# A change to a kernel

A Trainium2 kernel in raw Bass. Each change is traced through the code before it is run; then its result is given, and at the end why.

## The inputs

From the reference program:

~~~python
D_MODEL = 1024
BATCH = 1
SEQ = 512
DEPTH = 2
N_MIXERS = 2
SSM_GROUP = 16
SSM_GROUPS = D_MODEL // SSM_GROUP
SSM_STATE = 64
CONV_WIDTH = 3
FFN_HIDDEN = ((8 * D_MODEL + 3 * 256 - 1) // (3 * 256)) * 256
N_SSM_LAYERS = (DEPTH + 1) // 2
N_CONV_LAYERS = DEPTH // 2
RMS_EPS = 1e-6
DT_MIN = 1e-3
DT_MAX = 1e-1
N_ATTN_LAYERS = (DEPTH + 1) // 2
N_HGRN_LAYERS = DEPTH // 2
ATTN_HEAD_DIM = 64
ATTN_HEADS = D_MODEL // ATTN_HEAD_DIM
DILATED_PATTERNS = ((128, 1), (512, 4), (2048, 16))
N_GROUPS = len(DILATED_PATTERNS)
ROPE_THETA = 10000.0
HGRN_EXPAND = 128
HGRN_HEADS = D_MODEL // HGRN_EXPAND
HGRN_DK = HGRN_EXPAND
HGRN_DV = D_MODEL // HGRN_HEADS
HGRN_CHUNK = 64
D_FF = 4 * D_MODEL
LN_EPS = 1e-5
DEEPNORM_ALPHA = (2 * DEPTH) ** 0.25
DEEPNORM_BETA = (8 * DEPTH) ** -0.25
F32 = jnp.float32
_drawn_inputs = setup_inputs
def setup_inputs(seed=0):
    out = dict(first_inputs(seed))
    for name, value in second_inputs(seed + 1).items():
        if name != "x":
            out[name + "_2"] = value
    return out
def setup_inputs(seed=0):
    import zlib
    import numpy as np
    out = dict(_drawn_inputs(seed))
    spreads = {}
    factors = {'norm1_g': 4.498,
     'norm2_g': 6.319,
     'b_ada': 2.91,
     'ssm_a_re': 64.0,
     'ssm_a_im': 47.384,
     'ssm_log_step': 55.64,
     'ssm_b_re': 64.0,
     'ssm_b_im': 64.0,
     'ssm_c_re': 64.0,
     'ssm_c_im': 64.0,
     'final_g': 2.819,
     'hgrn_norm_g_2': 24.077,
     'lb_logits_2': 8.0}
    for name, (base, spread) in spreads.items():
        noise = np.random.default_rng([zlib.crc32(name.encode()), seed]).standard_normal(out[name].shape)
        drawn = base * np.exp(spread * noise) if base else spread * noise
        out[name] = __import__('jax').numpy.asarray(drawn.astype(out[name].dtype))
    for name, factor in factors.items():
        out[name] = (out[name] * factor).astype(out[name].dtype)
    return out
~~~

## The kernel

This version passes the check below. Parts that the changes do not touch are left out, as marked.

~~~python
import itertools
import math
from contextlib import ExitStack
import numpy as np
from concourse import mybir
from concourse.alu_op_type import AluOpType as ALU
F32 = mybir.dt.float32
F32R = mybir.dt.float32r
BF16 = mybir.dt.bfloat16
I32 = mybir.dt.int32
ACT = mybir.ActivationFunctionType
AX = mybir.AxisListType
P = 128
D = 1024
T = 512
KT = D // P
HALF = 4 * 512
# ... lines 18 to 20 left out
CL = 8
NC_S5 = T // CL
# ... lines 23 to 25 left out
N_ADA_PE = 8
# ... lines 27 to 61 left out
    before = 0 if n == 1 else 10 + 12 * (n - 2)
# ... lines 63 to 67 left out
    before = 0 if n == 1 else 7 + 9 * (n - 2)
# ... lines 69 to 85 left out
def build(nc, xT, xU, cT, cC, adap, adaw, bada, norms, s5a, s5bc, s5d, wstream, convw, lnp, hgn, lbl,
          rot, masks, hmask, consts, jsel, gsel, out):
    with ExitStack() as ctx:
        masks = masks.bitcast(BF16)
        def sem(name):
            return ctx.enter_context(nc.semaphore(name))
# ... lines 92 to 95 left out
        ident, ones_d, ones_h = cst[:, 0:P], cst[:, P:2 * P], cst[:, 2 * P:3 * P]
        MODS = sb("MODS", [P, 96])
        NRM = sb("NRM", [P, 5, KT])
# ... lines 99 to 103 left out
        S5D = sb("S5D", [P, KT])
        sq = sb("sq", [P, 2, T])
        Rn = sb("Rn", [P, T])
        land = ExitStack()
        ada_land = [sb("ada_land" + str(i), [P, HALF], c=land) for i in range(4)]
# ... lines 109 to 111 left out
        raw = sb("raw", [P, 2, HALF])
        PS = ctx.enter_context(nc.psum_tensor("PS", [P, 8, 512], F32))
# ... lines 114 to 121 left out
        AB_U = sb("AB_U", [P, 8, 16], c=s5)
        S5A = sb("S5A", [P, 3, 32], c=s5)
        BM = sb("BM", [P, 2, 64], c=s5)
        prmi = sb("prmi", [P, 32], I32, c=s5)
        XU = sb("XU", [P, 64, NC_S5], c=s5)
# ... lines 127 to 129 left out
        bada_s = sb("bada_s", [P, 48], c=s5)
        cs = sb("cs", [P, KT], c=s5)
        csb = sb("csb", [P, KT, 32], c=s5)
        arow = sb("arow", [P, T], c=s5)
# ... lines 134 to 136 left out
        GS = sb("GS", [P, P + 8], c=s5)
        ABg = sb("ABg", [P, 8, 16], c=s5)
        JS = sb("JS", [1, 8, P], c=s5)
        prm = sb("prm", [P, 24, 32], c=s5)
        AP_ = sb("AP_", [P, 2, 9, 32], c=s5)
        QP = sb("QP", [P, 2, 8, 32], c=s5)
        AB_f = sb("AB_f", [P, 2, KT], c=s5)
# ... lines 144 to 146 left out
        U_s = sb("U_s", [P, 2, 8, NC_S5], c=s5)
        rt = sb("rt", [P, 2, 4 * NC_S5], c=s5)
        Xin = sb("Xin", [P, 2, 4, NC_S5 + 1], c=s5)
# ... lines 150 to 155 left out
        Wh = sb("Wh", [P, 2, 2 * HALF], F32R, c=ws)
        Wl = sb("Wl", [P, 2, 2 * HALF], F32R, c=ws)
# ... lines 158 to 174 left out
        swp = (mu, Rn)
# ... lines 176 to 195 left out
        Hr = (Rn, HS1)
        Hon = tmp[:, 3, :]
        HV = sb("HV", [P, 4, 256], c=hg)
        SS = sb("SS", [P, 7, P], c=hg)
        hg.close()
        cv = ExitStack()
        CVb = sb("CVb", [P, 2 + T], c=cv)
        adab = sb("adab", [P, 2, HALF], c=cv)
# ... lines 204 to 210 stand in the diff
        x_in = sem("x_in")
        xu_in, xu2_in = sem("xu_in"), sem("xu2_in")
        late_in = sem("late_in")
        raw_in = [sem("raw_in0"), sem("raw_in1")]
        ada2_in = [sem("ada2_in0"), sem("ada2_in1")]
# ... lines 216 to 222 left out
        v_ord = sem("v_ord")
# ... lines 224 to 241 left out
            def step(self, ins):
                ins.then_inc(self.s, 1)
                self.n += 1
            def sync(self):
                self.eng.wait_ge(self.s, self.n)
            def link(self, ins):
                self.step(ins)
                self.sync()
        s5_s = {n: sem("s5_" + n) for n in (
            "fir", "mods", "cact", "ab", "sel", "rn", "ru", "abu", "tab", "e", "f", "tr", "ftc", "kx", "kf", "inc",
            "xin", "inter", "yi", "y", "gh", "gl", "xr", "us", "xu", "u", "f1", "row", "col", "rnp", "bb", "nc", "prm_a", "prm_v", "rot1")}
# ... lines 253 to 278 left out
        def w_part(w, wa, p, h, n):
            if P_ATTN <= p < P_ATTNO:
                return wa[p % 2][:, h * n:(h + 1) * n]
            return w[:, p % 2, h * HALF:h * HALF + n]
# ... lines 283 to 319 left out
        def qcoef(t, c):
            return QP[:, c, :, 4 * t:4 * t + 4].rearrange("p j (i o) -> p i j o", o=1).broadcast_to([P, 4, 8, 16])
        QPP = PS[:, 0, 0:384].rearrange("p (c j i) -> p c j i", c=2, j=8)
        def qcoef_ps(t, c):
            return QPP[:, c, :, 4 * t - 8:4 * t - 4].rearrange("p j (i o) -> p i j o", o=1).broadcast_to([P, 4, 8, 16])
        def bmat(t, c):
            return BC[:, c, 4 * t:4 * t + 4, :].rearrange("p i (o h) -> p i o h", o=1).broadcast_to([P, 4, 8, 16])
# ... lines 327 to 332 left out
        def twice(a):
            return a.rearrange("p (o n) -> p o n", o=1).broadcast_to([P, 2, H2])
# ... lines 335 to 338 left out
        def _(sp):
            sp.dma_start(S5A[:, :, :], s5a).then_inc(s5a_in, 16)
            sp.dma_start(cs[:, :], cC).then_inc(c_in, 16)
            sp.dma_start(X[:, :, :], xT).then_inc(x_in, 16)
            sp.dma_start(cst[:, 0:3 * P], consts[:, :]).then_inc(cst_in, 16)
# ... lines 344 to 358 stand in the diff
            def load(p, widths):
                for h in range(2):
                    if isinstance(p, int) and p == 0:
                        sp.wait_ge(ada_pe, N_ADA_PE - 1 + h)
                    else:
                        sp.wait_ge(split_l, 2 * p - 1 + h)
                    sp.dma_start(raw[:, h, 0:widths[h]], wstream[p][:, h * HALF:h * HALF + widths[h]]).then_inc(raw_in[h], 16)
            def load_run(first, end):
                with sp.Fori(0, end - first) as i:
# ... lines 368 to 380 left out
            sp.wait_ge(hid_l, HID["C"])
            for dst, src in ((ROT[:, :, :], rot[:, :, :]), (MK[:, :, :], masks[:, :, :])):
                sp.dma_start(dst, src).then_inc(late_in, 16)
            load_run(P_ATTN + 2, P_ATTNO)
            load_run(P_ATTNO, P_FFN_C + 2)
            sp.wait_ge(nm_x, tiles_done(5, 7, 1))
            for dst, src in ((HM[:, :, :], hmask[:, 0:4 * P].rearrange("p (r k) -> p r k", r=4)), (RST[:, :], hmask[:, 4 * P:4 * P + T])):
                sp.dma_start(dst, src).then_inc(late_in, 16)
# ... lines 389 to 392 left out
            sp.wait_ge(nm_l, normed_done(8, 7, 0))
            sp.dma_start(out[:, :, half(0)], X[:, :, half(0)]).then_inc(out_done, 16)
            for k in range(0, KT, 2):
                if k < 6:
                    sp.wait_ge(nm_l, normed_done(8, k + 1, 1))
                else:
                    sp.wait_ge(nm_y, 2)
                sp.dma_start(out[:, k:k + 2, half(1)], X[:, k:k + 2, half(1)]).then_inc(out_done, 16)
            sp.wait_ge(out_done, 16 * 5)
        @block.tensor
        def _(pe):
# ... lines 404 to 412 left out
                    mm(PS[:, b + 1, c], ones_d, X[:, KT - 1, c], start=False, stop=True).then_inc(nm_mean, 1)
                pe.wait_ge(nm_sq, squares_done(n, 7, h))
                mm(PS[:, b, c], ones_d, sq[:, 1, c], start=False, stop=True).then_inc(nm_mm, 1)
            pe.wait_ge(cst_in, 16)
            for k in range(KT):
# ... lines 418 to 444 stand in the diff
                    pe.wait_ge(s5_s["ftc"], 2 * t + c)
                for i in range(4):
                    last = nc.tensor.transpose(PS[:, 1, i * P:(i + 1) * P], Ft[:, t % 2, c, i, :, :].rearrange("p j h -> p (j h)"), ident)
                last.then_inc(s5_s["tr"], 1)
            def s5_lags(t):
# ... lines 450 to 454 left out
                for c in range(2):
                    for e in range(2):
                        r = slice(64 * e, 64 * e + 64)
                        mm(PS[r, 3, 0:64], Bb[r, b, c, :], first[c][r, 4 * t:4 * t + 4, :].rearrange("p i h -> p (i h)"),
                           start=c == 0, stop=c == 1, skip_group_check=True)
                pe.wait_ge(s5_s["e"], t + 1)
                for c in range(2):
                    for e in range(2):
                        r = slice(64 * e, 64 * e + 64)
                        last = mm(PS[r, 3, 64:], Bb[r, b, c, :], Et[r, b, c, 0:7, :, :].rearrange("p l i h -> p (l i h)"),
                                  start=c == 0, stop=c == 1, skip_group_check=True)
                last.then_inc(s5_s["kx"], 1)
            def s5_increments(t):
# ... lines 468 to 473 left out
                    for c in range(2):
                        for e in range(2):
                            last = mm(PS[64 * e:64 * e + 64, 4, c * 256 + i * 64:c * 256 + i * 64 + 64],
                                      FT[:, c, i, 64 * e:64 * e + 64], U_s[:, b, 4 * e + i, :], start=True, stop=True)
# ... lines 478 to 492 stand in the diff
                if t:
                    pe.wait_ge(s5_s["yi"], t)
                for i in range(4):
                    for c in range(2):
                        for e in range(2):
                            r = slice(64 * e, 64 * e + 64)
                            last = mm(PS[r, 5, i * P:(i + 1) * P], Xin[r, c, i, 0:NC_S5], Et[r, b, c, :, i, :], start=c == 0, stop=c == 1)
                last.then_inc(s5_s["inter"], 1)
                if t + 1 < KT:
                    s5_increments(t + 1)
                pe.wait_ge(s5_s["kf"], t + 1)
# ... lines 504 to 509 stand in the diff
                    for e in range(2):
                        r = slice(64 * e, 64 * e + 64)
                        last = mm(yp[r, :, l:CL], Kf[r, l, :], uv[r, :, 0:CL - l], start=l == 0, stop=False, skip_group_check=True)
                last.then_inc(s5_s["fir"], 1)
                pe.wait_ge(s5_s["yi"], t + 1)
                for j in range(CL):
                    for e in range(2):
                        r = slice(64 * e, 64 * e + 64)
                        last = mm(yp[r, :, j], Yi[r, j, :, :].rearrange("p g h -> p (g h)"), ident[r, 64 * e:64 * e + 64],
                                  start=False, stop=j == CL - 1, skip_group_check=True)
# ... lines 520 to 525 left out
            def product(p, s, kt, nt, xh, xl, by_k=False, ready=None, lead=4):
                wait_pair(p)
                w = nt * P
                def one(k, m):
                    if ready is not None and m == 0:
                        ready(k)
                    c0 = (k // 4) * HALF + (k % 4) * w + m * P
# ... lines 533 to 549 left out
            def first_product(p, nt, n, lead):
                wait_pair(p)
                s, w = p % 2, nt * P
                def one(k, m, c):
                    c0 = (k // 4) * HALF + (k % 4) * w + m * P
# ... lines 555 to 949 left out
            for i in range(2):
                mm(centred(i), ones_d, twice(nv[:, 0, c]), start=True, stop=False)
                mm(centred(i), ident, X[:, 4 + 2 * i:6 + 2 * i, c], start=False, stop=True).then_inc(nm_ctr, 1)
        @block.scalar
        def _(act):
# ... lines 955 to 968 left out
            def rsqrt_estimate(n, h):
# ... lines 970 to 972 left out
                A(Rn[:, c], nv[:, 1, c], ACT.Exp, scale=-0.5).then_inc(nm_r0, 1)
            def split(p, widths):
                s = p % 2
                for h in range(2):
                    act.wait_ge(raw_in[h], 16 * (2 + p + 1))
                    if h == 0 and p >= 2:
                        act.wait_ge(acc_ready, 4 * (p - 1))
                    nc.scalar.copy(w_high(p, h, widths[h]), raw[:, h, 0:widths[h]]).then_inc(split_h, 1)
            def split_half(p, h):
                act.wait_ge(raw_in[h], 16 * (2 + p + 1))
# ... lines 983 to 987 left out
                nc.scalar.copy(w_high(p, h, w), raw[:, h, 0:w]).then_inc(split_h, 1)
# ... lines 989 to 994 left out
            def normed(n, h, ks, shift):
                c = half(h)
                for k in ks:
                    act.wait_ge(nm_t, normed_done(n, k, h))
                    if shift is None:
                        nc.scalar.copy(class_half(Hh[:, k, :], h), X[:, k, c].rearrange("p (n r) -> p n r", r=4)).then_inc(nm_h, 1)
                        continue
                    t = tmp[:, k % 4, c]
                    if n == 8:
                        if h and k >= 4:
                            t = centred(0)[:, k - 4, :]
                        A(X[:, k, c], t, ACT.Identity, bias=shift(k), scale=LNP[:, 6, k:k + 1]).then_inc(nm_l, 1)
                        continue
                    A(Hh[:, k, c], t, ACT.Identity, bias=shift(k)).then_inc(nm_h, 1)
                    if n in LN_INDEX:
                        A(X[:, k, c], t, ACT.Identity, bias=shift(k)).then_inc(nm_xb, 1)
            def norm(n, shift=None):
# ... lines 1012 to 1014 left out
                if n == 2:
                    act.wait_ge(s5_s["mods"], 2)
# ... lines 1017 to 1039 left out
            A(csb[:, :, :], cs[:, :].rearrange("p (k o) -> p k o", o=1).broadcast_to([P, KT, 32]), ACT.Silu).then_inc(s5_s["cact"], 1)
# ... lines 1041 to 1044 left out
            A(PS[:, 0, 0:224], PH[:, :, :].rearrange("p k i -> p (k i)"), ACT.Sin).then_inc(s5_s["prm_a"], 1)
            A(SH[:, :, :], PH[:, :, :], ACT.Sin, scale=0.5).then_inc(s5_s["prm_a"], 1)
            nc.scalar.preload_act_table_set("natural_log_exp_and_others")
            squares(0, range(2, KT))
            act.wait_ge(nm_v, 1)
# ... lines 1050 to 1063 stand in the diff
                for c in range(2):
                    act.wait_ge(s5_s["tr"], 2 * t + c + 1)
                    nc.scalar.copy(FT[:, c, :, :].rearrange("p i s -> p (i s)"), PS[:, 1, :]).then_inc(s5_s["ftc"], 1)
                if t >= 2:
                    act.wait_ge(s5_s["kx"], t - 1)
                nc.scalar.copy(Bb[:, t % 2].rearrange("p c (i h) -> p c i h", i=4), Ft[:, t % 2, :, :, 0, :]).then_inc(s5_s["bb"], 1)
            def s5_u(t):
# ... lines 1071 to 1078 stand in the diff
                last.then_inc(s5_s["u"], 1)
# ... lines 1080 to 1085 stand in the diff
                    s5_ft(t + 1)
                act.wait_ge(s5_s["inter"], t + 1)
                if t:
                    act.wait_ge(s5_s["y"], t)
                nc.scalar.copy(Yi[:, :, :, :].rearrange("p j g h -> p g j h"),
# ... lines 1091 to 1093 left out
                if t + 2 < KT:
                    s5_uu(t + 2)
                act.wait_ge(s5_s["y"], t + 1)
                o.link(A(PS[:, 7, :], PS[:, 7, :], ACT.Gelu_apprx_tanh))
                nc.scalar.copy(Gh[:, t, :], PS[:, 7, :]).then_inc(s5_s["gh"], 1)
# ... lines 1099 to 1129 left out
            act.wait_ge(s5_s["mods"], 1)
# ... lines 1131 to 1147 left out
            def up_pair(p, func, g0, nt):
# ... lines 1149 to 1157 left out
                for m in range(nt):
                    t = hc[1] + m
                    act.wait_ge(hid_f, 10 + t + 1)
                    nc.scalar.copy(Gh[:, g0 + m, :], tmp[:, t % 4, :]).then_inc(hid_h, 1)
# ... lines 1162 to 1176 left out
            for j in range(8):
# ... lines 1178 to 1186 left out
                nc.scalar.copy(Gh[:, j, :], tmp[:, 3, :]).then_inc(hid_h, 1)
# ... lines 1188 to 1205 left out
            def attn_exp(un, r):
                for h in range(2):
                    act.wait_ge(at_s["max"], 8 * un + 2 * r + h + 1)
                    j = 2 * (r % 2) + h
                    A(Pr[h][:, :], Pr[h][:, :], ACT.Exp, bias=sm[:, 0, j:j + 1], scale=-1.0, accum_out=sm[:, 1, j:j + 1]).then_inc(at_s["p"], 1)
            def attn_pt(un, r):
                for h in range(2):
# ... lines 1213 to 1215 left out
                    nc.scalar.copy(PT[h][:, :], PS[:, 4 + h, :]).then_inc(at_s["ptc"], 1)
            def attn_v0t(un):
# ... lines 1218 to 1220 left out
                for f in range(2):
                    nc.scalar.copy(by_block(V0T, f), by_class2(PS[:, attn_bank(un, 6), :], f)).then_inc(at_s["v0t"], 1)
            def attn_v12(un, i):
# ... lines 1224 to 1226 left out
                nc.scalar.copy(V12[:, 2 * i - 14:2 * i - 12, :].rearrange("p r e -> p (r e)"), PS[:, attn_bank(un, i), :]).then_inc(at_s["v"], 1)
            def attn_v0(un):
                for i, lo, hi in ((9, 0, 4), (10, 4, 6)):
                    act.wait_ge(at_s["v0x"], 2 * un + i - 8)
                    nc.scalar.copy(V0[:, lo:hi, :].rearrange("p j e -> p (j e)"), PS[:, attn_bank(un, i), 0:(hi - lo) * P]).then_inc(at_s["v0"], 1)
# ... lines 1232 to 1306 left out
            def hg_copy_values(un):
# ... lines 1308 to 1312 left out
                nc.scalar.copy(HV[:, :, :], PS[:, bank:bank + 2, :].rearrange("p b (r e) -> p (b r) e", r=2)).then_inc(hg_s["v"], 1)
            def hg_core(un, p2, p3):
                for h in range(2):
# ... lines 1316 to 1318 left out
                    nc.scalar.copy(HkT[h][:, :], PS[:, HB[un][h] + 1, :]).then_inc(hg_s["ktc"], 1)
                split_next(p2)
                for h in range(2):
# ... lines 1322 to 1324 left out
                    nc.scalar.copy(Hkd[h][:, :], PS[:, HO[un][h], :]).then_inc(hg_s["oc"], 1)
# ... lines 1326 to 1330 left out
                for h in range(2):
# ... lines 1332 to 1336 left out
                    nc.scalar.copy(Gh[:, g, :], Hon[:, :]).then_inc(hg_s["gh"], 1)
# ... lines 1338 to 1352 left out
        def _(dve):
            o = Order(dve, v_ord)
            V_ = nc.vector
            TT, TS, STT = V_.tensor_tensor, V_.tensor_scalar, V_.scalar_tensor_tensor
            link, step, sync = o.link, o.step, o.sync
            def low(p, widths):
                s = p % 2
                for h in range(2):
                    dve.wait_ge(split_h, 2 * p + h + 1)
                    w = w_high(p, h, widths[h]).bitcast(F32)
                    TT(w_low(p, h, widths[h]), raw[:, h, 0:widths[h]], w, ALU.subtract).then_inc(split_l, 1)
            def low_half(p, h):
                dve.wait_ge(split_h, 2 * p + h + 1)
                w = half_width(p)[h]
                TT(w_low(p, h, w), raw[:, h, 0:w], w_high(p, h, w).bitcast(F32), ALU.subtract).then_inc(split_l, 1)
# ... lines 1368 to 1375 left out
            pr = [prm[:, i, :] for i in range(24)]
# ... lines 1377 to 1436 left out
            TT(pr[12], pr[12], pr[12], ALU.mult).then_inc(s5_s["prm_v"], 1)
# ... lines 1438 to 1451 left out
            TS(pr[16], ar[:, 1, :], -1.0, None, ALU.add).then_inc(s5_s["rot1"], 1)
            def double(k, lo, hi):
                n, w = 1 << k, hi - lo
                def both(a):
                    return a.rearrange("p (o i) c -> p o i c", o=1).broadcast_to([P, 2, w, n])
                y = rot_s[:, :, k + 1, lo:hi].rearrange("p x (i o) -> p x i o", o=1).broadcast_to([P, 2, w, n])
                p0 = PS[:, 6:8, :].rearrange("p b n -> p (b n)")[:, 0:2 * w * n].rearrange("p (x i c) -> p x i c", x=2, i=w)
                p1 = ct[:, 0:2 * w * n].rearrange("p (x i c) -> p x i c", x=2, i=w)
                step(TT(p0, both(CS[:, 0, lo:hi, 0:n]), y, ALU.mult))
                link(TT(p1, both(CS[:, 1, lo:hi, 0:n]), y, ALU.mult))
                step(TT(CS[:, 0, lo:hi, n:2 * n], p0[:, 1], p1[:, 0], ALU.subtract))
                link(TT(CS[:, 1, lo:hi, n:2 * n], p0[:, 0], p1[:, 1], ALU.add))
            for k in range(4):
                double(k, 0, 32)
            dve.wait_ge(nm_mm, 8)
            TS(PS[:, 7, :], PS[:, 7, :], RMS_EPS, None, ALU.add).then_inc(nm_v, 1)
            double(4, 0, 16)
            dve.wait_ge(nm_r0, 1)
            link(STT(yv[:, :], yv[:, :], -0.5, PS[:, 7, :], ALU.mult, ALU.mult))
            STT(Rn[:, :], yv[:, :], 1.5, PS[:, 5, :], ALU.add, ALU.mult).then_inc(s5_s["rn"], 1)
            dve.wait_ge(s5_s["rn"], 1)
            def s5_u(t):
                if t >= 2:
                    dve.wait_ge(s5_s["fir"], t - 1)
                STT(u_s[:, t % 2, :], X[:, t, :], AB_f[:, 0, t:t + 1], PS[:, 2, :], ALU.mult, ALU.mult).then_inc(s5_s["xr"], 1)
            def s5_uu(t):
                if t >= 2:
                    dve.wait_ge(s5_s["inc"], t - 1)
                if t == 2:
                    dve.wait_ge(xu2_in, 16)
                TT(U_s[:, t % 2], XU[:, 8 * t:8 * t + 8, :], PS[:, 0, 448:].rearrange("p (o c) -> p o c", o=1).broadcast_to([P, 8, NC_S5]),
                   ALU.mult).then_inc(s5_s["xu"], 1)
            def s5_kf(t):
# ... lines 1485 to 1487 left out
                link(TT(Kf[:, :, :], PS[:, 3, :].rearrange("p (l n) -> p l n", l=8), BM[:, 0:1, :].broadcast_to([P, 8, 64]), ALU.mult))
                STT(Kf[:, 0, :], BM[:, 1, :], S5D[:, t:t + 1], Kf[:, 0, :], ALU.mult, ALU.add).then_inc(s5_s["kf"], 1)
            def s5_f1(t):
                b = t % 2
                p0 = PS[:, 6, :].rearrange("p (i j h) -> p i j h", i=4, j=8)
                p1 = rt[:, :, :].rearrange("p x n -> p (x n)").rearrange("p (i j h) -> p i j h", i=4, j=8)
                coef = qcoef_ps if t >= 2 else qcoef
                step(TT(p0, coef(t, 0), bmat(t, 1), ALU.mult))
                link(TT(p1, coef(t, 1), bmat(t, 0), ALU.mult))
                if t >= 2:
                    dve.wait_ge(s5_s["tr"], 2 * t - 2)
                    dve.wait_ge(s5_s["bb"], t - 1)
                TT(Ft[:, b, 1], p0, p1, ALU.add).then_inc(s5_s["f1"], 1)
                dve.wait_ge(s5_s["f1"], t + 1)
            fl = "p i c -> p (i c)"
            def s5_states(t):
                def twice(a):
                    return a.rearrange("p (o n) -> p o n", o=1).broadcast_to([P, 2, 4 * NC_S5])
# ... lines 1506 to 1515 left out
                for c in range(2):
                    step(V_.tensor_tensor_scan(S[:, c], rho, Q[:, c], 0.0, ALU.mult, ALU.add))
# ... lines 1518 to 1524 left out
                step(TT(Xin[:, 0, :, 1:], q[0], r2[1], ALU.subtract))
                step(TT(Xin[:, 1, :, 1:], q[1], r2[0], ALU.add))
                sync()
                dve.sem_inc(s5_s["xin"], 1)
# ... lines 1529 to 1567 stand in the diff
                    s5_kf(t)
                    low(0, half_width(0))
                if t + 1 < KT:
                    s5_u(t + 1)
                if t + 2 < KT:
# ... lines 1573 to 1578 stand in the diff
            def ada2(a):
                dve.wait_ge(ada2_in[a % 2], 16 * (a // 2 + 1))
                for m in range(2):
                    w = adab[:, a % 2, m * D:(m + 1) * D]
                    x = 2 * ADA2[a] + m
# ... lines 1584 to 1588 left out
            def add_square(n, k, h=0):
                f = first_halved(n)
                c = slice(0, T) if k < f else half(h)
# ... lines 1592 to 1595 left out
            for j in range(4):
# ... lines 1597 to 1606 left out
                if j == 3:
                    link(TT(MODS[:, 24:40], MODS[:, 24:40], bada2[:, 8:24], ALU.add))
                    link(STT(AM[:, 1, :], MODS[:, 32:40], 1.0, NRM[:, 1, :], ALU.add, ALU.mult))
                    dve.sem_inc(s5_s["mods"], 1)
# ... lines 1611 to 1632 left out
            NORM = {
# ... lines 1634 to 1636 left out
                4: (lambda k: NRM[:, 4, k:k + 1], None, RMS_EPS),
# ... lines 1638 to 1642 left out
            def rstd(n, h, early=False):
                gain, bias, eps = NORM[n]
# ... lines 1645 to 1666 left out
            def scaled(n, k, h):
                gain, bias, eps = NORM[n]
                c = half(h)
                t = tmp[:, k % 4, c]
                if n in LN_INDEX:
                    if k >= AHEAD:
                        link(TT(t, X[:, k, c], mu[:, c], ALU.subtract))
                    STT(t, t, gain(k), Rn[:, c], ALU.mult, ALU.mult).then_inc(nm_t, 1)
                elif bias is None:
                    STT(X[:, k, c], X[:, k, c], gain(k), Rn[:, c], ALU.mult, ALU.mult).then_inc(nm_t, 1)
                else:
                    STT(t, X[:, k, c], gain(k), Rn[:, c], ALU.mult, ALU.mult).then_inc(nm_t, 1)
            def last_pair(k):
# ... lines 1680 to 1684 left out
                TT(t, t, twice(Rn[:, c]), ALU.mult).then_inc(nm_t, 2)
            def last_half():
# ... lines 1687 to 1694 left out
                for k in (0, 2):
                    TT(tmp[:, k:k + 2, c], tmp[:, k:k + 2, c], twice(Rn[:, c]), ALU.mult).then_inc(nm_t, 2)
# ... lines 1697 to 1705 left out
            def lowp(n, k, h):
                gain, bias, eps = NORM[n]
# ... lines 1708 to 1712 left out
                else:
                    STT(Hl[:, k, c], tmp[:, k % 4, c], bias(k), hh[:, c], ALU.add, ALU.subtract).then_inc(nm_l, 1)
# ... lines 1715 to 1837 left out
            def swiglu(p0, g2, n):
                p = p0
                for tiles in DFF_CHUNKS0:
# ... lines 1841 to 1849 left out
                    for d in range(2):
                        if tiles == DFF_CHUNKS0[2] and d == 1:
                            if n == 2:
# ... lines 1853 to 1856 left out
                                dve.sem_inc(s5_s["mods"], 1)
# ... lines 1858 to 1951 left out
            def attn_max(un, r):
                dve.wait_ge(at_s["s"], 4 * un + r + 1)
                for h in range(2):
                    j = 2 * (r % 2) + h
                    V_.tensor_tensor_reduce(Pr[h][:, :], PS[:, 4 + h, :], MK[:, r, :], -0.125, 3.0e38, ALU.add, ALU.min, sm[:, 0, j:j + 1]).then_inc(at_s["max"], 1)
# ... lines 1957 to 1962 left out
            def attn_out(un, lo=0, hi=4, bank=6):
                dve.wait_ge(at_s["o"], 4 * un + hi)
                src = PS[:, bank, lo * P:hi * P].rearrange("p (r n) -> p r n", r=hi - lo)
# ... lines 1966 to 2000 left out
            def hg_gates(un):
# ... lines 2002 to 2010 left out
                for h in range(2):
                    g = 2 * un + h
                    dve.wait_ge(hg_s["ln"], g + 1)
                    V_.tensor_tensor_scan(Hb[h][:, :], RST[:, :], Hf[h][:, :], 0.0, ALU.mult, ALU.add).then_inc(hg_s["b"], 1)
                    dve.wait_ge(hg_s["b"], g + 1)
                    bb = Hb[h][:, :].rearrange("p (c i) -> p c i", i=64)
                    TT(Hf[h][:, :].rearrange("p (c i) -> p c i", i=64), bb[:, :, 63:64].broadcast_to([P, 8, 64]), bb, ALU.subtract).then_inc(hg_s["bd"], 1)
# ... lines 2018 to 2102 left out
        def _(pool):
            g_ = nc.gpsimd
            n = [0]
            def link(ins):
                ins.then_inc(pord, 1)
                n[0] += 1
                pool.wait_ge(pord, n[0])
            pord = sem("pool_ord")
            TTg = g_.tensor_tensor
            def step(ins):
                ins.then_inc(pord, 1)
                n[0] += 1
            ar, ai = AP_[:, 0, :, :], AP_[:, 1, :, :]
            pr, lr, li = [prm[:, i, :] for i in range(24)], prm[:, 0, :], S5A[:, 1, :]
# ... lines 2117 to 2133 left out
            step(TTg(pr[18], pr[16], lr, ALU.mult))
            step(TTg(pr[19], ai[:, 1, :], li, ALU.mult))
            step(TTg(pr[20], ai[:, 1, :], lr, ALU.mult))
            step(TTg(pr[21], pr[16], li, ALU.mult))
            squared(1)
            step(TTg(pr[18], pr[18], pr[19], ALU.add))
            step(TTg(pr[20], pr[20], pr[21], ALU.subtract))
            square(2)
            step(TTg(QP[:, 0, 0, :], pr[18], pr[17], ALU.mult))
            step(TTg(QP[:, 1, 0, :], pr[20], pr[17], ALU.mult))
# ... lines 2144 to 2146 left out
            products4(ar[:, 1:8, :], ai[:, 1:8, :], rep(QP[:, 0, 0, :], 7), rep(QP[:, 1, 0, :], 7), 7)
            sums2(QP[:, 0, 1:8, :], QP[:, 1, 1:8, :], 7)
# ... lines 2149 to 2159 left out
            def s5_e(t):
                b, i0 = t % 2, 4 * t
                def coef(c):
                    return AP_[:, c, 1:, i0:i0 + 4].rearrange("p j (i o) -> p j i o", o=1).broadcast_to([P, 8, 4, 16])
                def mat(m):
                    return m[:, i0:i0 + 4, :].rearrange("p (o i) h -> p o i h", o=1).broadcast_to([P, 8, 4, 16])
# ... lines 2166 to 2185 left out
            pool.dma_start(bada2[:, :], bada[:, 16:96]).then_inc(c2_in, 16)
            for a in range(len(ADA2)):
                if a >= 2:
                    pool.wait_ge(ada2_used, a - 1)
                pool.dma_start(adab[:, a % 2, :], adaw[ADA2[a] - N_ADA_PE]).then_inc(ada2_in[a % 2], 16)
def layout(x, c, norm1_g, norm2_g, w_ada, b_ada, ssm_a_re, ssm_a_im, ssm_log_step, ssm_b_re, ssm_b_im, ssm_c_re, ssm_c_im,
# ... lines 2192 to 2195 left out
    def col(v):
        v = np.asarray(v).reshape(*np.shape(v)[:-1], KT, P)
        return np.ascontiguousarray(np.moveaxis(v, -1, 0))
    x = np.asarray(x)[0]
    a = {}
    a["xT"] = np.ascontiguousarray(x.T.reshape(KT, P, T).transpose(1, 0, 2))
# ... lines 2202 to 2208 stand in the diff
    n1, n2 = np.asarray(norm1_g), np.asarray(norm2_g)
    a["norms"] = col(np.stack([n1[0], n2[0], n1[1], n2[1], np.asarray(final_g)]))
    def states(v):
        v = np.asarray(v)
        v = v.reshape(8, 2, 4, 64, *v.shape[2:])
        v = np.moveaxis(v, (1, 3), (0, 1))
        return np.ascontiguousarray(v.reshape(P, 32, *v.shape[4:]))
    ls = np.broadcast_to(np.asarray(ssm_log_step)[0][:, None], (64, 64))
    a["s5a"] = np.ascontiguousarray(np.stack([states(np.asarray(ssm_a_re)[0]), states(np.asarray(ssm_a_im)[0]), states(ls)], 1))
    a["s5bc"] = np.ascontiguousarray(np.stack([states(np.asarray(ssm_b_re)[0]), states(np.asarray(ssm_b_im)[0]),
                                               states(np.asarray(ssm_c_re)[0].transpose(0, 2, 1)), states(np.asarray(ssm_c_im)[0].transpose(0, 2, 1))], 1))
    a["s5d"] = col(np.asarray(ssm_d)[0])
    pairs = []
    def add(w):
        k = w.shape[0] // P
        n = w.shape[1]
        w = np.ascontiguousarray(w).reshape(k, P, n).transpose(1, 0, 2)
        blk = np.zeros((P, 2, HALF), f)
        blk[:, 0, :4 * n] = w[:, 0:4].reshape(P, -1)
        blk[:, 1, :(k - 4) * n] = w[:, 4:].reshape(P, -1)
        pairs.append(blk.reshape(P, 2 * HALF))
    wo = np.asarray(ssm_w_out)[0]
# ... lines 2231 to 2241 left out
    swiglu(np.asarray(w_ffn_in)[0], np.asarray(w_ffn_out)[0])
    wc = np.asarray(conv_w_in)[0].reshape(D, 3, 8, P)
    for j in range(8):
        add(wc[:, :, j].reshape(D, 384))
    for j in range(2):
        add(np.asarray(conv_w_out)[0][:, 512 * j:512 * j + 512])
    swiglu(np.asarray(w_ffn_in)[1], np.asarray(w_ffn_out)[1])
    wa = np.asarray(attn_w_in_2)[0].reshape(D, 3, 3, 8, P)
# ... lines 2250 to 2253 left out
    for j in range(2):
        add(np.asarray(attn_w_out_2)[0][:, 512 * j:512 * j + 512])
# ... lines 2256 to 2261 left out
    sq_relu(np.asarray(ffn_w_up_2)[0], np.asarray(ffn_w_down_2)[0])
    wh = np.asarray(hgrn_w_in_2)[0].reshape(D, 3, 4, 256)
# ... lines 2264 to 2270 left out
    for j in range(2):
        add(np.asarray(hgrn_w_out_2)[0][:, 512 * j:512 * j + 512])
    sq_relu(np.asarray(ffn_w_up_2)[1], np.asarray(ffn_w_down_2)[1])
    a["wstream"] = np.stack(pairs)
    a["convw"] = col(np.asarray(conv_w)[0])
# ... lines 2276 to 2330 left out
~~~

## The check

Each version is built for the chip and then run in the instruction-level simulator with its race detector on. The run must end, and the outputs must be finite and agree with the reference within bounds. A version can fail by a data race, a semaphore race, a deadlock, NaN or inf, wrong values, a read of memory that it has not written, or a refusal by the build. The simulator fills memory that was never written with NaN and refuses most reads of bytes that still belong to an earlier tile. The race detector takes semaphore waits and drains, with what follows from them, as order. Queue order serves between TensorE's matmuls and transposes, except in the row-tile case below; on another engine it does not order a compute instruction's write after an earlier compute instruction's read, whatever the distance. It also counts as data races, when nothing orders them, two engines on one PSUM bank and 32-partition quadrant, reads included; two matmuls from different row tiles of one tiling mode into one bank and quadrant; and two Pool instructions in which different Q7 cores both read or both write the same 16 partitions, the cores being counted from each operand's start partition. A wait on an engine's compute instruction covers its earlier compute instructions. Most reads of SBUF or PSUM bytes last written under another tensor's name are refused, padding included.

## Change 1, to the kernel above

~~~diff
--- before.py
+++ after.py
@@ -204,7 +204,7 @@
         c_act2 = sb("c_act2", [P, D], c=cv)
         bada2 = sb("bada2", [P, 80], c=cv)
         cv.close()
-        consts_in = sem("consts_in")
+        consts_in, lag_in = sem("consts_in"), sem("lag_in")
         s5a_in, bc_in, c_in, cst_in = sem("s5a_in"), sem("bc_in"), sem("c_in"), sem("cst_in")
         land_in = [sem("land_in" + str(i)) for i in range(4)]
         ada_pe, rho_done = sem("ada_pe"), sem("rho_done")
@@ -344,15 +344,18 @@
             for a in range(2):
                 sp.dma_start(raw[:, a, :], adap[a]).then_inc(raw_in[a], 16)
             sp.dma_start(BC[:, :, :, :], s5bc).then_inc(bc_in, 16)
-            for i in range(4):
+            for i in range(2):
                 sp.dma_start(ada_land[i][:, :], adap[2 + i]).then_inc(land_in[i], 16)
-            for dst, src in ((BM[:, :, :], hmask[:, 4 * P + T:].rearrange("p (x n) -> p x n", x=2)), (NRM[:, :, :], norms), (bada_s[:, :], bada[:, 0:48]),
-                             (S5D[:, :], s5d), (GS[:, :], gsel), (JS[:, :, :], jsel)):
+            sp.dma_start(XU[:, 0:16, :], xU[:, 0:16, :]).then_inc(xu_in, 16)
+            for dst, src in ((GS[:, :], gsel), (JS[:, :, :], jsel), (NRM[:, :, :], norms), (bada_s[:, :], bada[:, 0:48])):
                 sp.dma_start(dst, src).then_inc(consts_in, 16)
+            for i in range(2, 4):
+                sp.dma_start(ada_land[i][:, :], adap[2 + i]).then_inc(land_in[i], 16)
+            for dst, src in ((BM[:, :, :], hmask[:, 4 * P + T:].rearrange("p (x n) -> p x n", x=2)), (S5D[:, :], s5d)):
+                sp.dma_start(dst, src).then_inc(lag_in, 16)
             for a in range(6, N_ADA_PE):
                 sp.wait_ge(ada_pe, a - 5)
                 sp.dma_start(raw[:, a % 2, :], adap[a]).then_inc(raw_in[a % 2], 16)
-            sp.dma_start(XU[:, 0:16, :], xU[:, 0:16, :]).then_inc(xu_in, 16)
             sp.dma_start(XU[:, 16:64, :], xU[:, 16:64, :]).then_inc(xu2_in, 16)
             for dst, src in ((LNP[:, :, :], lnp), (CW[:, :, :], convw), (HG[:, :], hgn), (LB[:, 0:2, :], lbl)):
                 sp.dma_start(dst, src).then_inc(late_in, 16)
@@ -418,27 +421,35 @@
                 pe.wait_ge(nm_sq, k + 1)
                 mm(PS[:, 7, :], ones_d, sq[:, k % 2, :], start=k == 0, stop=k == KT - 1).then_inc(nm_mm, 1)
             pe.wait_ge(s5_s["cact"], 1)
-            for k in range(N_ADA_PE):
-                if k == N_ADA_PE - 2:
-                    pe.wait_ge(consts_in, 16 * 6)
-                    pe.wait_ge(s5_s["rn"], 1)
-                    rr = Rn[0:1, :].rearrange("p (c j) -> p j c", j=CL)
-                    for j in range(CL):
-                        last = mm(PS[:, 5, 0:NC_S5], JS[:, j, :], rr[:, j, :], start=j == 0, stop=j == CL - 1)
-                    last.then_inc(s5_s["ru"], 1)
-                if 2 <= k < 6:
-                    pe.wait_ge(land_in[k - 2], 16)
-                    w = ada_land[k - 2][:, :]
+            def ada_sums(d):
+                if 2 <= d < 6:
+                    pe.wait_ge(land_in[d - 2], 16)
+                    w = ada_land[d - 2][:, :]
                 else:
-                    pe.wait_ge(raw_in[k % 2], 16 if k < 2 else 32)
-                    w = raw[:, k % 2, :]
-                for a in range(4):
-                    last = mm(PS[32 * a:32 * a + 32, 3, :], csb[:, k, :], w[:, a * T:(a + 1) * T], start=k == 0, stop=k == KT - 1, skip_group_check=True)
+                    pe.wait_ge(raw_in[d % 2], 16 if d < 2 else 32)
+                    w = raw[:, d % 2, :]
+                j = d % 4
+                for g in range(4):
+                    last = mm(PS[32 * g:32 * g + 32, 3, :], csb[:, 2 * j + g // 2, :], w[:, g * T:(g + 1) * T], start=j == 0, stop=j == 3, skip_group_check=True)
                 last.then_inc(ada_pe, 1)
-            pe.wait_ge(s5_s["row"], 1)
-            for j in range(4):
-                last = mm(PS[:, 4, 4 * j:4 * j + 4], arow[:, j * P:(j + 1) * P], ident.rearrange("p (a x) -> p a x", a=4)[:, :, 0], start=True, stop=True)
-            last.then_inc(s5_s["col"], 1)
+            def ada_columns(ph):
+                pe.wait_ge(s5_s["row"], ph + 1)
+                for j in range(4):
+                    last = mm(PS[:, (4, 7)[ph], 4 * j:4 * j + 4], arow[:, j * P:(j + 1) * P], ident.rearrange("p (a x) -> p a x", a=4)[:, :, 0], start=True, stop=True)
+                last.then_inc(s5_s["col"], 1)
+            def ada_select(ph):
+                pe.wait_ge(s5_s["ab"], ph + 1)
+                mm(PS[:, (4, 7)[ph], 64:128], GS[:, 0:P], ABg[:, 4 * ph:4 * ph + 4, :].rearrange("p g a -> p (g a)"), start=True, stop=True).then_inc(s5_s["sel"], 1)
+            for d in range(4):
+                ada_sums(d)
+            ada_columns(0)
+            pe.wait_ge(consts_in, 16 * 4)
+            pe.wait_ge(s5_s["rn"], 1)
+            rr = Rn[0:1, :].rearrange("p (c j) -> p j c", j=CL)
+            for j in range(CL):
+                last = mm(PS[:, 5, 0:NC_S5], JS[:, j, :], rr[:, j, :], start=j == 0, stop=j == CL - 1)
+            last.then_inc(s5_s["ru"], 1)
+            ada_select(0)
             def s5_transposes(t, c):
                 pe.wait_ge(s5_s[("f", "f1")[c]], t + 1)
                 if t or c:
@@ -478,15 +489,19 @@
                 last.then_inc(s5_s["inc"], 1)
             s5_transposes(0, 0)
             s5_transposes(0, 1)
-            pe.wait_ge(s5_s["ab"], 1)
-            mm(PS[:, 5, P:2 * P], GS[:, 0:P], ABg[:, :, :].rearrange("p g a -> p (g a)"), start=True, stop=True).then_inc(s5_s["sel"], 1)
+            for d in range(4, 7):
+                ada_sums(d)
             pe.wait_ge(s5_s["abu"], 1)
             s5_increments(0)
+            ada_sums(7)
+            ada_columns(1)
             for t in range(KT):
                 b = t % 2
                 if t + 1 < KT:
                     s5_transposes(t + 1, 0)
                 s5_lags(t)
+                if t == 0:
+                    ada_select(1)
                 if t + 1 < KT:
                     s5_transposes(t + 1, 1)
                 pe.wait_ge(s5_s["xin"], t + 1)
@@ -504,6 +519,8 @@
                 pe.wait_ge(s5_s["us"], t + 1)
                 if t:
                     pe.wait_ge(s5_s["gl"], t)
+                else:
+                    pe.wait_ge(s5_s["abu"], 2)
                 yp = PS[:, 7, :].rearrange("p (c j) -> p c j", j=CL)
                 uv = u_s[:, b, :].rearrange("p (c j) -> p c j", j=CL)
                 for l in range(CL):
@@ -1050,14 +1067,14 @@
             o.link(A(yv[:, :], PS[:, 7, :], ACT.Ln))
             o.link(A(PS[:, 5, :], yv[:, :], ACT.Exp, scale=-0.5))
             A(yv[:, :], PS[:, 5, :], ACT.Square).then_inc(nm_r0, 1)
+            act.wait_ge(ada_pe, 4)
+            nc.scalar.copy(arow[:, :], PS[:, 3, :]).then_inc(s5_s["row"], 1)
             act.wait_ge(bc_in, 16)
             nc.scalar.mul(nC[:, :, :, :], BC[:, 2:4, :, :], -1.0).then_inc(s5_s["nc"], 1)
             act.wait_ge(s5_s["prm_v"], 2)
             nc.scalar.copy(RHO[:, :, 1:], prm[:, 12, :].rearrange("p (i o) -> p i o", o=1).broadcast_to([P, 32, NC_S5 - 1])).then_inc(rho_done, 1)
             act.wait_ge(s5_s["rn"], 1)
             nc.scalar.copy(PS[:, 2, :], Rn[:, :]).then_inc(s5_s["rnp"], 1)
-            act.wait_ge(ada_pe, N_ADA_PE)
-            nc.scalar.copy(arow[:, :], PS[:, 3, :]).then_inc(s5_s["row"], 1)
             def s5_ft(t):
                 if t:
                     act.wait_ge(s5_s["inc"], t)
@@ -1071,8 +1088,8 @@
                 act.wait_ge(s5_s["xr"], t + 1)
                 A(u_s[:, t % 2, :], u_s[:, t % 2, :], ACT.Identity, bias=AB_f[:, 1, t:t + 1]).then_inc(s5_s["us"], 1)
             def s5_uu(t):
-                if t == 0:
-                    act.wait_ge(s5_s["abu"], 1)
+                if t in (0, 4):
+                    act.wait_ge(s5_s["abu"], 1 + t // 4)
                 act.wait_ge(s5_s["xu"], t + 1)
                 for g in range(8):
                     last = A(U_s[:, t % 2, g, :], U_s[:, t % 2, g, :], ACT.Identity, scale=AB_U[:, g, t:t + 1], bias=AB_U[:, g, 8 + t:9 + t])
@@ -1080,6 +1097,9 @@
             s5_ft(0)
             s5_uu(0)
             s5_u(0)
+            act.wait_ge(ada_pe, N_ADA_PE)
+            act.wait_ge(s5_s["col"], 1)
+            nc.scalar.copy(arow[:, :], PS[:, 3, :]).then_inc(s5_s["row"], 1)
             s5_uu(1)
             for t in range(KT):
                 if t + 1 < KT:
@@ -1529,39 +1549,50 @@
             def s5_low(t):
                 dve.wait_ge(s5_s["gh"], t + 1)
                 TT(Gl[:, t, :], PS[:, 7, :], Gh[:, t, :].bitcast(F32), ALU.subtract).then_inc(s5_s["gl"], 1)
+            def mods(ph):
+                b, t = PS[:, (4, 7)[ph], :], slice(4 * ph, 4 * ph + 4)
+                sums = b[:, 0:16].rearrange("p (j k a) -> p k a j", j=4, k=2)
+                dve.wait_ge(s5_s["col"], ph + 1)
+                z = pr[8 + ph]
+                link(TT(z[:, 0:8].rearrange("p (a j) -> p a j", a=2), sums[:, 0], bada_s[:, 0:16].rearrange("p (a n) -> p a n", a=2)[:, :, t], ALU.add))
+                step(TT(b[:, 32:36], z[:, 0:4], sums[:, 1, 0], ALU.add))
+                link(TT(b[:, 24:28], z[:, 4:8], sums[:, 1, 1], ALU.add))
+                link(STT(b[:, 28:32], b[:, 24:28], 1.0, NRM[:, 0, t], ALU.add, ALU.mult))
+                step(V_.tensor_copy(AB_f[:, :, t], b[:, 28:36].rearrange("p (a t) -> p a t", a=2)))
+                TT(ABg[:, 4 * ph:4 * ph + 4, :].rearrange("p x (y n) -> p (x y) n", y=2), b[:, 28:36].rearrange("p (o x) -> p o x", o=1).broadcast_to([P, 8, 8]),
+                   GS[:, P:].rearrange("p (g o) -> p g o", o=1).broadcast_to([P, 8, 8]), ALU.mult).then_inc(s5_s["ab"], 1)
+            def chunk_mods(ph):
+                dve.wait_ge(s5_s["sel"], ph + 1)
+                V_.tensor_copy(AB_U[:, :, :].rearrange("p g (a t) -> p g a t", a=2)[:, :, :, 4 * ph:4 * ph + 4],
+                               PS[:, (4, 7)[ph], 64:128].rearrange("p (g a t) -> p g a t", g=8, a=2)).then_inc(s5_s["abu"], 1)
             dve.wait_ge(bc_in, 16)
+            double(4, 16, 32)
+            dve.wait_ge(consts_in, 16 * 4)
+            mods(0)
             dve.wait_ge(s5_s["tab"], 1)
             s5_f1(0)
-            double(4, 16, 32)
-            double(5, 0, 16)
             dve.wait_ge(s5_s["ru"], 1)
             link(V_.tensor_copy(PS[:, 0, 448:], PS[:, 5, 0:NC_S5]))
             dve.wait_ge(xu_in, 16)
             s5_uu(0)
-            s5_f1(1)
-            dve.wait_ge(consts_in, 16 * 6)
-            dve.wait_ge(s5_s["col"], 1)
-            sums, bias = PS[:, 4, 0:16].rearrange("p (j a) -> p j a", j=4), bada_s[:, 0:16].rearrange("p (a j) -> p j a", a=4)
-            step(TT(PS[:, 4, 40:48].rearrange("p (a j) -> p j a", a=2), sums[:, :, 0:2], bias[:, :, 0:2], ALU.add))
-            link(TT(PS[:, 4, 24:32].rearrange("p (a j) -> p j a", a=2), sums[:, :, 2:4], bias[:, :, 2:4], ALU.add))
-            link(STT(PS[:, 4, 32:40], PS[:, 4, 24:32], 1.0, NRM[:, 0, :], ALU.add, ALU.mult))
-            step(V_.tensor_copy(AB_f[:, :, :].rearrange("p a t -> p (a t)"), PS[:, 4, 32:48]))
-            TT(ABg[:, :, :], PS[:, 4, 32:48].rearrange("p (o x) -> p o x", o=1).broadcast_to([P, 8, 16]),
-               GS[:, P:].rearrange("p (g o) -> p g o", o=1).broadcast_to([P, 8, 16]), ALU.mult).then_inc(s5_s["ab"], 1)
-            dve.wait_ge(s5_s["sel"], 1)
-            V_.tensor_copy(AB_U[:, :, :].rearrange("p g a -> p (g a)"), PS[:, 5, P:2 * P]).then_inc(s5_s["abu"], 1)
+            chunk_mods(0)
             sync()
             dve.wait_ge(s5_s["rnp"], 1)
             dve.wait_ge(x_in, 16)
             s5_u(0)
-            double(5, 16, 32)
-            link(V_.tensor_copy(QPP[:, :, :, :], QP[:, :, :, 8:32]))
-            s5_uu(1)
+            double(5, 0, 8)
             dve.wait_ge(rho_done, 1)
             s5_states(0)
+            mods(1)
+            s5_f1(1)
+            s5_uu(1)
+            link(V_.tensor_copy(QPP[:, :, :, :], QP[:, :, :, 8:32]))
+            dve.wait_ge(lag_in, 16 * 2)
             for t in range(KT):
                 if t < KT - 1:
                     s5_kf(t)
+                if t == 0:
+                    chunk_mods(1)
                 if t:
                     s5_low(t - 1)
                 if t == KT - 1:
@@ -1573,6 +1604,8 @@
                     s5_uu(t + 2)
                 if t + 2 < KT:
                     s5_f1(t + 2)
+                if t in (1, 3, 5):
+                    double(5, 4 * t + 4, 4 * t + 12)
                 if t + 1 < KT:
                     s5_states(t + 1)
             s5_low(KT - 1)
@@ -2202,7 +2235,7 @@
     a["xU"] = np.ascontiguousarray(x.reshape(NC_S5, CL, 64, 16)[:, ::-1].transpose(1, 3, 2, 0).reshape(P, 64, NC_S5))
     a["cT"] = np.ascontiguousarray(np.broadcast_to(np.asarray(c), (P, D)))
     a["cC"] = np.ascontiguousarray(np.asarray(c).reshape(KT, P).T)
-    a["adap"] = np.ascontiguousarray(np.asarray(w_ada)[0][:, 0:HALF].reshape(KT, P, HALF))
+    a["adap"] = np.ascontiguousarray(np.asarray(w_ada)[0][:, 0:HALF].reshape(4, 2, P, 2, 2, 512).transpose(4, 0, 2, 1, 3, 5).reshape(N_ADA_PE, P, HALF))
     wa1 = np.asarray(w_ada).transpose(0, 2, 1).reshape(2 * N_ADA, 2, P, D).transpose(0, 2, 1, 3).reshape(2 * N_ADA, P, HALF)
     a["adaw"] = np.ascontiguousarray(wa1[N_ADA_PE:])
     a["bada"] = np.ascontiguousarray(np.asarray(b_ada).reshape(96, P).T)
~~~

### Trace

1. The diff in order.
- New semaphore `lag_in`.
- SP: `ada_land[0:2]`, then `XU[:, 0:16]`, then GS, JS, NRM and bada_s on `consts_in` (4 DMAs), then `ada_land[2:4]`, then BM and S5D on `lag_in` (2 DMAs).
- PE: `ada_sums(d)`, `ada_columns(ph)` (bank 4, then 7) and `ada_select(ph)` (same banks, columns 64:128). Blocks 4 to 7 move behind the first transposes. The t=0 FIR gains a wait on `abu` 2.
- ACT: `arow` is copied twice (`row` 1 and 2); `s5_uu` waits on `abu` at t=0 and t=4.
- DVE: `mods`, `chunk_mods`, `double(5, ...)` in four pieces; `s5_f1(1)`, `s5_uu(1)` and the QPP copy move.
- Host: `adap` is permuted.

2. Does the new weight layout match the sums? `reshape(4, 2, P, 2, 2, 512)` has axes j, kk, P, A, h, col. After `transpose(4, 0, 2, 1, 3, 5)` the block is d = 4h+j and its free offset is kk·1024 + A·512 + col. `ada_sums` uses `csb[:, 2 * j + g // 2]` with g = 2kk+A, so row tile 2j+kk meets its own weights. d=5 gives j=1, h=1, k tiles 2 and 3. Output row 32g holds the sum of one kk parity for shift (A=0) or scale (A=1), columns h·512 onwards. Correct.

3. Reassembly. The column matmul puts `arow[32g, 128j+m]` at column 4j+g. `"p (j k a) -> p k a j"` reads g = 2k+a. z[0:4] is shift parity 0 plus bias tiles 4ph..4ph+3, and z[4:8] is scale with bias tiles 8+4ph onwards. `b[:, 32:36]` and `b[:, 24:28]` add parity 1; `b[:, 28:32]` is (1+scale)·gain. Columns 28:36 are then scale and shift, which is the order of `AB_f[:, 0]` and `AB_f[:, 1]`. Each DVE instruction has only one PSUM tensor input (z is SBUF), as the Trainium skill's PSUM page requires. ABg's slice has 4·16 = 64 elements, read as g, a, t. The select gives 64 columns and `chunk_mods` places them at `g, 8a + 4ph + t`, where `s5_uu` reads t and 8+t. Values hold.

4. Bank 3. `ada_sums(3)` raises `ada_pe` to 4 and ACT copies the bank; PE waits `row` 1 in `ada_columns(0)` before `ada_sums(4)` overwrites it with start=True. The second copy waits `ada_pe` 8, and PE waits `row` 2 before `s5_lags(0)` writes bank 3. For `arow`, ACT waits `col` 1 before rewriting it. No overlap.

5. Bank 4. PE columns, then DVE behind `col` 1. PE's select waits `ab` 1, which covers every earlier DVE access; DVE reads behind `sel` 1; `s5_increments(0)` comes after `pe.wait_ge(s5_s["abu"], 1)`. Closed.

6. Bank 7 is the new place. Earlier users are ACT Ln and the DVE `STT` that gives Rn; PE has waited `rn` 1. Could `double` still reach bank 7? `p0` takes 2·w·n floats: `double(4,16,32)` is 2·16·16 = 512, and `double(5,0,8)` and each later piece are 2·8·32 = 512. All stay in bank 6. The old width 16 at k=5 would have reached bank 7. Next, `mods(1)` is behind `col` 2, the select behind `ab` 2, `chunk_mods(1)` behind `sel` 2, and the t=0 FIR behind `abu` 2. The select's start clears written-bits in bank 7, but nothing is accumulating there. The body of `s5_states` is partly left out; `states(1)` already coexists with the FIR of t=0 on bank 7, and `states(0)` precedes `mods(1)` on DVE with a `sync()` at its end.

7. Are the CS rows ready? States t needs rows 4t..4t+3. States 0 and 1 use rows 0..7, done by `double(5,0,8)`. At t=1 rows 8:16 are made before `s5_states(2)`; at t=3 rows 16:24 before states 4; at t=5 rows 24:32 before states 6. Bank 6 was last read by `s5_f1(t+2)`, which ends in a wait on `f1`; at t=5 that is `s5_f1(7)`, which exists. The allocations of `ct` and `rot_s` are left out, so whether they alias something now live cannot be checked.

8. `s5_f1(1)` now follows `s5_states(0)`; both use `rt`, and the states' `sync()` precedes the rewrite. The QPP copy is linked before `s5_f1(2)` reads it.

9. AB_f and AB_U are written in halves while ACT may read the first half. `mods(1)` writes t 4:8 of both rows and ACT reads `AB_f[:, 1, 0:1]`: distinct elements. `AB_U` likewise. The t=4 read has `abu` 2. DVE's `s5_u(4)` comes after many links following `mods(1)`; ACT's reads of AB_f come behind `xr`.

10. Loads. `raw[0]` for a=6 waits `ada_pe` 1 and a=7 waits 2, matching d=0 and d=1. The weight stream waits `ada_pe` 7 and 8, matching d=6 and d=7. `consts_in` tops at 64 and all visible waits ask 64. `lag_in` tops at 32, asked before `s5_kf(0)` reads BM and S5D. `ada_land[2:4]` are now read after the first transposes. What overlays them is left out; Gh and Gl, first written after the first y, would be safe.

11. Does it deadlock? PE: row 1 (needs ada_pe 4), rn, ru, ab 1, f, f1 1, sums 4..6, abu 1, increments (ACT's u, behind xu 1), sum 7, row 2. ACT reaches row 2 after `s5_u(0)`, which needs xr 1; DVE gives that after chunk_mods(0) and rnp, neither of which needs row 2. DVE `states(0)` needs increments(0), issued before PE waits row 2. `mods(1)` needs col 2. ACT's `s5_uu(1)` needs xu 2, after f1(1), with no return to ACT's later work. In loop t=0, PE issues select(1) before it waits kf 1, and DVE waits sel 2 after kf(0). No cycle.

12. Scratch `pr[8]` and `pr[9]`: in `mods` DVE's write of each is covered by a link. A Pool reader in the left-out lines could conflict, since `mods(0)` runs before the `tab` wait; the printed Pool lines touch 16 to 21, and ACT reads 12.

13. Weighing: no fault shows in the printed lines. The riskiest new access is bank 7, closed by `pe.wait_ge(s5_s["abu"], 2)` and the 512-float doubles. The residue is hidden aliasing of `pr[8]`, `ct` and `ada_land`. The forecast is a pass.

Verdict before the run: it passes the check (chance of passing: 82 in 100).

### Result

The version passed the check. It also gave the right result on a Trainium2 chip.

## Why change 1 passed

A near version failed with a data race:

~~~text
PsumBankConflict: PSUM bank conflict (core 0): DVE READ(PS) and the earlier PE WRITE(PS) both use PSUM bank 5, partitions 0-31, and nothing orders them: the earlier instruction is PE instruction #37 and engine DVE is only synchronized with PE instructions through #36.
Prior Instruction I-434 :  PE Matmult wait:S[s5_ab]>=1 out=[dt.float32@PS_set+2688:[[4096, 128], [1, 64]]] in=[dt.float32@ABg_set:[[128, 128], [1, 64]], dt.float32@GS_set:[[136, 128], [1, 128]]] start_tensor_calc=True stop_tensor_calc=True tile_size=(128, 128) tile_position=(0, 0)  update:S[s5_sel]++1
[cut]
~~~

From that version to this one:

~~~diff
--- before.py
+++ after.py
@@ -440,5 +440,5 @@
             def ada_select(ph):
                 pe.wait_ge(s5_s["ab"], ph + 1)
-                mm((PS[:, 5, P:P + 64], PS[:, 7, 64:128])[ph], GS[:, 0:P], ABg[:, 4 * ph:4 * ph + 4, :].rearrange("p g a -> p (g a)"), start=True, stop=True).then_inc(s5_s["sel"], 1)
+                mm(PS[:, (4, 7)[ph], 64:128], GS[:, 0:P], ABg[:, 4 * ph:4 * ph + 4, :].rearrange("p g a -> p (g a)"), start=True, stop=True).then_inc(s5_s["sel"], 1)
             for d in range(4):
                 ada_sums(d)
@@ -1565,5 +1565,5 @@
                 dve.wait_ge(s5_s["sel"], ph + 1)
                 V_.tensor_copy(AB_U[:, :, :].rearrange("p g (a t) -> p g a t", a=2)[:, :, :, 4 * ph:4 * ph + 4],
-                               (PS[:, 5, P:P + 64], PS[:, 7, 64:128])[ph].rearrange("p (g a t) -> p g a t", g=8, a=2)).then_inc(s5_s["abu"], 1)
+                               PS[:, (4, 7)[ph], 64:128].rearrange("p (g a t) -> p g a t", g=8, a=2)).then_inc(s5_s["abu"], 1)
             dve.wait_ge(bc_in, 16)
             double(4, 16, 32)
~~~

The easiest place to break is the bank that takes the first select product. PE issues `ada_select(0)` right after the `ru` matmuls and holds it only with `pe.wait_ge(s5_s["ab"], ph + 1)`. DVE raises `ab` in `mods(0)`, before it reads PSUM bank 5 in `link(V_.tensor_copy(PS[:, 0, 448:], PS[:, 5, 0:NC_S5]))`. That copy waits for `ru`, not `sel`.

The near version wrote the product to `PS[:, 5, P:P + 64]`. Its message names I-434, a PE write at PS_set+2688, which is 5·512 + 128, against a DVE read of bank 5. DVE was synchronized only through PE #36 (likely the last `ru` matmul), while the select is #37. The columns differ, but the check's rule counts the bank and quadrant; the Trainium skill's PSUM page says the same for the chip.

Here `PS[:, (4, 7)[ph], 64:128]` puts it in bank 4. All DVE accesses of bank 4 in `mods(0)` come no later than the instruction that raises `ab`. DVE next touches that bank in `chunk_mods(0)`, after `sel`. PE writes it again only after `pe.wait_ge(s5_s["abu"], 1)`. The second select, in bank 7, is fenced by `ab` 2, `sel` 2 and `abu` 2.

The trace in hindsight. The forecast was right. Step 5 decided it: `ab`, `sel` and `abu` fence bank 4. The trace never looked at the bank 5 read that the near version's select conflicted with, and it ranked bank 7 as the riskiest.

Step 6 is false in "the DVE `STT` that gives Rn" as a user of bank 7. That instruction reads `PS[:, 5, :]`; the linked `STT` before it reads `PS[:, 7, :]`. Step 12 is false in that the printed Pool lines touch only rows 16 to 21 of `prm`: they also read row 0, as `lr`. That does not reach `pr[8]` or `pr[9]`.

Steps 6, 7, 10 and 12 leaned on left-out lines: the body of `s5_states`, the allocations of `ct` and `rot_s`, what overlays `ada_land`, and Pool's use of `pr[8]` and `pr[9]`. The simulator pass shows that no check fired over them with these inputs, and the separate chip run gave the right result.

To carry over. When a matmul's output moves to another PSUM bank or its issue point moves earlier, list every other engine's access to that bank, whatever the columns, and check that each one either is covered by the semaphore the matmul waits on (raised by that access, by a later compute instruction of its engine, or behind a wait or drain for it), or comes behind a wait for the matmul.
